# A change to a kernel

A Trainium2 kernel in Tile. Each change is traced through the code before it is run; then its result is given, and at the end why.

## The inputs

From the reference program:

~~~python
D_MODEL = 1024
BATCH = 1
SEQ = 1024
DEPTH = 1
MIX_WIDTH = D_MODEL
PLE_DIM = 256
DA_WIDTH = MIX_WIDTH // 2
DA_HEADS = 4
DA_V_DIM = DA_WIDTH // DA_HEADS
DA_HEAD_DIM = DA_V_DIM // 2
ROT_DIM = DA_HEAD_DIM // 4
ROPE_THETA = 500000.0
Q_BLOCK = 128
HG_WIDTH = MIX_WIDTH - DA_WIDTH
HG_HEADS = 4
HG_KEY_DIM = HG_WIDTH // HG_HEADS
HG_VAL_DIM = HG_WIDTH // HG_HEADS
CHUNK = 64
D_FF = 2816
CONV_WIDTH = 3
EPS = 1e-6
IN_SPLIT_SIZES = (
    DA_HEADS * 2 * DA_HEAD_DIM,
    DA_HEADS * 2 * DA_HEAD_DIM,
    DA_HEADS * DA_V_DIM,
    HG_HEADS * HG_KEY_DIM,
    HG_HEADS * HG_KEY_DIM,
    HG_HEADS * HG_KEY_DIM,
    HG_HEADS * HG_VAL_DIM,
    HG_HEADS * HG_VAL_DIM,
)
IN_COLS = sum(IN_SPLIT_SIZES)
IN_SPLIT_POINTS = tuple(int(c) for c in np.cumsum(IN_SPLIT_SIZES)[:-1])
kernel_name = "hybrid_diffattn_hgrn2_convglu_encoder"
_drawn_inputs = setup_inputs
def setup_inputs(seed: int = 0) -> dict:
    key = jax.random.key(seed)
    ks = jax.random.split(key, 24)
    f32 = jnp.float32
    def nrm(k, shape, scale):
        return jax.random.normal(k, shape, f32) * scale
    def gain(k, shape):
        return 1.0 + 0.05 * jax.random.normal(k, shape, f32)
    x = nrm(ks[0], (BATCH, SEQ, D_MODEL), 1.0)
    p = nrm(ks[1], (DEPTH, BATCH, SEQ, PLE_DIM), 1.0)
    offsets = jax.random.randint(ks[2], (BATCH, 1), 0, 1024, dtype=jnp.int32)
    positions = offsets + jnp.arange(SEQ, dtype=jnp.int32)[None, :]
    return {
        "x": x,
        "p": p,
        "positions": positions,
        "norm_mix_g": gain(ks[3], (DEPTH, D_MODEL)),
        "w_in": nrm(ks[4], (DEPTH, D_MODEL, IN_COLS), D_MODEL ** -0.5),
        "lam_q1": nrm(ks[5], (DEPTH, DA_HEAD_DIM), 0.1),
        "lam_k1": nrm(ks[6], (DEPTH, DA_HEAD_DIM), 0.1),
        "lam_q2": nrm(ks[7], (DEPTH, DA_HEAD_DIM), 0.1),
        "lam_k2": nrm(ks[8], (DEPTH, DA_HEAD_DIM), 0.1),
        "da_subln_g": gain(ks[9], (DEPTH, DA_V_DIM)),
        "hg_lb_gamma": gain(ks[10], (2, DEPTH + 1, HG_HEADS * HG_KEY_DIM)),
        "hg_norm_g": gain(ks[11], (DEPTH, HG_VAL_DIM)),
        "w_out": nrm(ks[12], (DEPTH, MIX_WIDTH, D_MODEL), MIX_WIDTH ** -0.5),
        "norm_ffn_g": gain(ks[13], (DEPTH, D_MODEL)),
        "w_ffn_gate": nrm(ks[14], (DEPTH, D_MODEL, D_FF), D_MODEL ** -0.5),
        "w_ffn_up": nrm(ks[15], (DEPTH, D_MODEL, D_FF), D_MODEL ** -0.5),
        "ffn_conv_w": nrm(ks[16], (DEPTH, CONV_WIDTH, D_FF), CONV_WIDTH ** -0.5),
        "ffn_conv_b": nrm(ks[17], (DEPTH, D_FF), 0.02),
        "w_ffn_down": nrm(ks[18], (DEPTH, D_FF, D_MODEL), D_FF ** -0.5),
        "norm_ple_g": gain(ks[19], (DEPTH, D_MODEL)),
        "w_ple": nrm(ks[20], (DEPTH, PLE_DIM, D_MODEL), PLE_DIM ** -0.5),
        "w_ple_gate": nrm(ks[21], (DEPTH, D_MODEL, D_MODEL), D_MODEL ** -0.5),
        "final_norm_g": gain(ks[22], (D_MODEL,)),
    }
def setup_inputs(seed=0):
    import zlib
    import numpy as np
    out = dict(_drawn_inputs(seed))
    spreads = {}
    factors = {'lam_q1': 64.0,
     'lam_k2': 3.056,
     'hg_lb_gamma': 3.796,
     'hg_norm_g': 2.912,
     'ffn_conv_b': 6.298,
     'norm_ple_g': 24.345,
     'da_subln_g': 2.764}
    for name, (base, spread) in spreads.items():
        noise = np.random.default_rng([zlib.crc32(name.encode()), seed]).standard_normal(out[name].shape)
        drawn = base * np.exp(spread * noise) if base else spread * noise
        out[name] = jnp.asarray(drawn.astype(out[name].dtype))
    for name, factor in factors.items():
        out[name] = (out[name] * factor).astype(out[name].dtype)
    return out
~~~

## The kernel

This version passes the check below. Parts that the changes do not touch are left out, as marked.

~~~python
from contextlib import ExitStack, nullcontext
import numpy as np
import concourse.bass as bass
from concourse import mybir
F32 = mybir.dt.float32
F32R = mybir.dt.float32r
I32 = mybir.dt.int32
U8 = mybir.dt.uint8
AF = mybir.ActivationFunctionType
ALU = mybir.AluOpType
AX = mybir.AxisListType
PSUM = bass.MemoryType.PSUM
P = 128
S = 1024
D = 1024
NS = S // P
EPS = 1e-6
# ... lines 18 to 20 left out
NF = D_FF // P
MAGIC = 12582912.0
SPILLED = (0, 1, 2, 4, 5, 6)
_PI_DIGITS = "3.14159265358979323846264338327950288419716939937510582097494459230781640628620899"
def _turn_parts(scale):
# ... lines 26 to 29 left out
    c1 = round(c * 2**13)
    r = c - Decimal(c1) / 2**13
    c2 = round(r * 2**26)
    r -= Decimal(c2) / 2**26
    return c1 / 2.0**13, c2 / 2.0**26, float(np.float32(float(r)))
def _constants():
    half = 8
# ... lines 37 to 45 left out
    msk[:, 7, :] = np.eye(P, dtype=np.float32)
    return cst, msk
def vw(ap, dims, off=0):
    return bass.AP(ap.tensor, ap.offset + off, [list(ap.ap[0])] + [list(d) for d in dims])
def f32(ap):
    return ap.bitcast(F32)
class Net:
# ... lines 53 to 66 stand in the diff
        self.od = [pool_dram.tile([P, S], F32, name=f"od{i}") for i in range(8)]
        self.md = [pool_dram.tile([P, S], F32, name=f"md{i}") for i in range(NF)]
    def n(self, s):
        self.uid += 1
        return f"{s}{self.uid}"
    def d(self, shape, dt=F32, name="d"):
        return self.pool_d.tile([P] + shape, dt, tag="d", name=self.n(name))
    def w(self, shape, name="w"):
# ... lines 75 to 84 stand in the diff
        return self.psD.tile([P, 512], F32, tag="D", name=self.n("D"))
    def B(self):
        return self.psB.tile([P, 1024], F32, tag="B", name=self.n("B"))
    def Sm(self):
        return self.psS.tile([P, 512], F32, tag="S", name=self.n("S"))
    def split(self, src, mk, lo_eng=None, hi_eng=None):
        nc = self.nc
        hi, lo = mk(), mk()
        self.split_into(hi, lo, src, lo_eng, hi_eng)
        return hi, lo
    def split_into(self, hi, lo, src, lo_eng=None, hi_eng=None):
        nc = self.nc
        if hi_eng is None:
            nc.scalar.activation(hi, src, AF.Copy)
        else:
            hi_eng.tensor_copy(hi, src)
        (lo_eng or nc.vector).tensor_tensor(out=lo, in0=src, in1=f32(hi), op=ALU.subtract)
    def mm3(self, out, terms, new=True):
# ... lines 103 to 110 stand in the diff
        e = self.nc.vector
        y = self.small(k, tag + "y")
        e.tensor_scalar(y.bitcast(I32), vh.bitcast(I32), -0.5, 519526879.0, ALU.mult, ALU.add)
        a = self.small(k, tag + "a")
        for _ in range(3):
# ... lines 116 to 123 left out
    def norm_tile(self, x, gb, tag, out=None, scratch=None):
        nc = self.nc
        xs = out if out is not None else self.c([1024])
        ssq = self.small(1, tag + "q")
        nc.scalar.activation(xs if scratch is None else scratch, x, AF.Square, accum_out=ssq)
        v = self.small(1, tag + "v")
        nc.vector.tensor_scalar(v, ssq, -0.5 / D, -0.5 * EPS, ALU.mult, ALU.add)
        r = self.rsq(v, 1, tag)
        nc.vector.scalar_tensor_tensor(xs, x, r, gb, ALU.mult, ALU.mult)
        return xs
    def new_hT(self):
        return [[[self.d([4, 512], F32R, "hT") for _ in range(2)] for _ in range(2)] for _ in range(2)]
    def put_hT(self, hT, xs, s):
        nc = self.nc
        half, o = s // 4, (s % 4) * 128
        for dg in range(2):
            ps = self.Sm()
            for j in range(4):
                k = dg * 4 + j
                nc.tensor.transpose(ps[:, j * 128:(j + 1) * 128], xs[:, k * 128:(k + 1) * 128], self.ident)
            hi, lo = hT[half][dg]
            pv = ps.rearrange("p (j s) -> p j s", j=4)
            self.split_into(hi[:, :, o:o + 128], lo[:, :, o:o + 128], pv)
    def hT_l(self, hT, k, s):
        hi, lo = hT[s // 4][k // 4]
        o = (s % 4) * 128
        return hi[:, k % 4, o:o + 128], lo[:, k % 4, o:o + 128]
    def hT_r(self, hT, k, half):
        hi, lo = hT[half][k // 4]
        return hi[:, k % 4, :], lo[:, k % 4, :]
    def setup(self):
# ... lines 155 to 157 left out
        self.ident = cst[:, 0:128]
        self.invf = cst[:, 128:136]
        self.gb = self.gb_load("norm_mix_g")
# ... lines 161 to 167 stand in the diff
        self.msk = g.tile([P, 8, P], U8, name="msk")
        mf = self.c([8, P])
        nc.sync.dma_start(out=mf, in_=t["msk"])
# ... lines 171 to 178 left out
        ps = self.Sm()
# ... lines 180 to 183 left out
        self.cb = lambda f: cols[:, 66 + f: 67 + f]
# ... lines 185 to 213 left out
    def setup_rotary(self):
# ... lines 215 to 222 left out
        ps = self.Sm()
# ... lines 224 to 258 left out
        for shift, nm in ((0.25, "cos16"), (0.0, "sin16")):
# ... lines 260 to 268 left out
            self.rot.append(tab)
    def first_norm(self):
        nc = self.nc
        self.hT = self.new_hT()
        x = self.t["x"]
        xts = []
# ... lines 275 to 313 stand in the diff
        t = {}
        def cols(i, name):
            hi, lo = self.wcols(self.t["w_in"][0], 1536 + 512 * i + h * 128)
            yield
            dst = t[i] = self.c([1024], name=name)
            for half in range(2):
                ps = self.D()
                self.mm3(ps, [((hi[:, k, :], lo[:, k, :]), self.hT_r(self.hT, k, half)) for k in range(8)])
                self.nc.vector.tensor_copy(dst[:, half * 512:half * 512 + 512], ps)
# ... lines 323 to 337 left out
    def hg_in_v(self, h, st):
        nc, w, hT = self.nc, self.t["w_in"][0], self.hT
        wp = self.wpair(w, 3072 + h * 128, 3584 + h * 128)
        yield
        v, gs = self.c([8, 128], name="v"), self.c([8, 128], name="gs")
        for s2 in range(4):
# ... lines 344 to 349 left out
            nc.scalar.activation(v[:, o2, :], pv[:, :, 0, :], AF.Copy)
            nc.scalar.activation(gs[:, o2, :], pv[:, :, 1, :], AF.Copy)
            yield 5.2
        sg = self.c([8, 128], name="sg")
        nc.scalar.activation(sg, gs, AF.Sigmoid)
        nc.gpsimd.tensor_tensor(out=gs, in0=gs, in1=sg, op=ALU.mult)
        st.extend([v, gs])
    def hgrn(self, h, st):
        nc = self.nc
# ... lines 359 to 365 stand in the diff
        ps = self.B()
        for c in range(8):
            sl = slice(c * 128, c * 128 + 128)
            nc.tensor.matmul(ps[:, sl], kd[:, sl], q[:, sl], start=True, stop=True)
# ... lines 370 to 372 left out
        for l in range(7):
# ... lines 374 to 377 left out
            X = self.c2([1024], name="X")
# ... lines 379 to 436 left out
        oT = self.oT[4 + h] = (self.c2 if 4 + h in SPILLED else self.c)([1024], name="oT")
# ... lines 438 to 451 left out
        for half in range(2):
# ... lines 453 to 458 left out
    def da_v(self, hp, out):
        nc, w = self.nc, self.t["w_in"][0]
        wp = self.wpair(w, 1024 + hp * 256, 1024 + hp * 256 + 128)
        yield
        v = [self.c([8, 128], name="v") for _ in range(2)]
        for s2 in range(4):
            ps = self.D()
            for j in range(2):
                s = s2 * 2 + j
                self.mm3(ps[:, j * 256:(j + 1) * 256], [(self.hT_l(self.hT, k, s), wp[k]) for k in range(8)])
            pv = ps.rearrange("p (j z c) -> p j z c", j=2, z=2)
            for z in range(2):
# ... lines 471 to 479 stand in the diff
            ps = self.D()
            for j in range(2):
                s = s2 * 2 + j
                self.mm3(ps[:, j * 256:(j + 1) * 256], [(self.hT_l(self.hT, k, s), wp[k]) for k in range(8)])
            pv = ps.rearrange("p (s z c) -> p s z c", s=2, z=2)
            o = slice(2 * (s2 % 2), 2 * (s2 % 2) + 2)
            nc.scalar.activation(qk[s2 // 2][:, o, 0, :], pv[:, :, 0, :], AF.Copy, scale=0.125)
            nc.scalar.activation(qk[s2 // 2][:, o, 1, :], pv[:, :, 1, :], AF.Copy)
            yield 5.2
        tmp = self.c([2, 2, 4, 4, 16])
        for half in range(2):
            t = qk[half]
            X = vw(t, [[256, 4], [64, 4], [1, 16]])
            tm = tmp[:, half]
            for i in range(2):
                nc.gpsimd.tensor_tensor(out=tm[:, i], in0=X, in1=vw(self.rot[i], [[16, 4], [0, 4], [1, 16]], half * 64),
                                        op=ALU.mult)
            nc.vector.tensor_tensor(out=vw(t, [[256, 4], [64, 4], [1, 8]]), in0=tm[:, 0, :, :, 0:8],
                                    in1=tm[:, 1, :, :, 8:16], op=ALU.subtract)
            nc.vector.tensor_tensor(out=vw(t, [[256, 4], [64, 4], [1, 8]], 8), in0=tm[:, 0, :, :, 8:16],
                                    in1=tm[:, 1, :, :, 0:8], op=ALU.add)
        yield "late"
        for z in range(2):
            hi, lo = self.c([1024], F32R, "qkT"), self.c([1024], F32R, "qkT")
            for half in range(2):
                ps = self.D() if mk is None else self.Sm()
                for j in range(4):
                    nc.tensor.transpose(ps[:, j * 128:(j + 1) * 128], qk[half][:, j, z, :], self.ident)
                sl = slice(half * 512, half * 512 + 512)
                self.split_into(hi[:, sl], lo[:, sl], ps)
            if h >= 1:
                other = self.c([1024], F32R, "qkT")
                A, B = slice(0, 64), slice(64, 128)
                for to, a in ((other[B], hi[B]), (other[A], (hi if z else lo)[B]), (hi[B], (hi if z else lo)[A])):
                    nc.sync.dma_start(out=f32(to), in_=f32(a))
                out.append((hi, other, lo))
            else:
                out.append((hi, lo))
        yield 1.8
    def attn(self, h, qkT, v):
# ... lines 520 to 522 left out
        oT = self.oT[h] = (self.c2 if h in SPILLED else self.c)([1024], name="oT")
# ... lines 524 to 595 left out
        fin_norm(1)
        yield 0.0
# ... lines 598 to 615 stand in the diff
        self.mm3(ps, [((sp[k][0][:, sl], sp[k][1][:, sl]), wp[k]) for k in range(4)])
        xs = self.xr[s][:, n * 512:n * 512 + 512]
        self.nc.vector.tensor_tensor(out=xs, in0=ps, in1=xs, op=ALU.add)
    def out_a(self):
        wp = self.wout(0, 0)
        yield
        sp = []
        for k in range(4):
# ... lines 624 to 633 stand in the diff
        for n in range(2):
            for s in range(NS):
                self.out_piece(s, n, wp, sp)
                yield 2.6
            if n == 0:
                wp = self.wout(0, 1)
    def w2(self, shape, dt=F32R):
        return self.pool_w2.tile([P] + shape, dt, tag="w2", name=self.n("w2"))
    def ct(self, shape, dt=F32, name="ct"):
        return self.pool_ct.tile([P] + shape, dt, tag="ct", name=self.n(name))
    def wf(self, shape):
        return self.pool_w.tile([P] + shape, F32, tag="w", name=self.n("wf"))
    def out_b(self):
# ... lines 647 to 653 stand in the diff
        mkr = lambda: self.raw([4, 256])
        self.ahead = []
        self.pin = None
        for s in range(NS):
            if s % 4 == 0:
                sl = slice(s * 128, s * 128 + 512)
# ... lines 660 to 674 stand in the diff
            if s:
# ... lines 676 to 688 stand in the diff
        else:
            parts = []
            for k0 in (0, 2):
                if name == "t4" and k0 == 0:
                    t = self.d([2, 2, 512], F32R, "T")
                    parts.append((k0, 2, t[:, 0], t[:, 1]))
                else:
                    mk = self.ct if name == "t3" else self.c
                    parts.append((k0, 2, mk([2, 512], F32R, "T"), mk([2, 512], F32R, "T")))
        self.T[name] = parts
    def t_put(self, name, src, o, lo_eng):
        for k0, nk, hi, lo in self.T[name]:
            self.split_into(hi[:, :, o:o + 128], lo[:, :, o:o + 128], src[:, k0:k0 + nk, :], lo_eng)
    def t_k(self, name, k):
        for k0, nk, hi, lo in self.T[name]:
            if k0 <= k < k0 + nk:
                return hi[:, k - k0, :], lo[:, k - k0, :]
    def put_T(self, y, s):
# ... lines 707 to 745 left out
        for i in range(2):
            k = slice(2 * i, 2 * i + 2)
            p.tensor_tensor(out=t4[:, k, :], in0=b21[i], in1=t2[:, k, :], op=ALU.subtract)
# ... lines 749 to 752 left out
    def load_x(self):
        nc, t = self.nc, self.t
# ... lines 755 to 761 stand in the diff
            gb = self.c([1024], name="gb")
# ... lines 763 to 774 stand in the diff
        raws = raws or self.s_raw(w, c0, mk)
        a11, a12, a21, a22 = [raws[i][:, :, j * 128:j * 128 + 128] for j in range(2) for i in range(2)]
        src = dict(a11=a11, a12=a12, a22=a22)
        def get(name):
            if name == "s2":
                pin = self.pin
                z12, z34 = [self.w2([2, 4, 128], F32) for _ in range(2)]
                s1, s2, s3, s4 = z12[:, 0], z12[:, 1], z34[:, 0], z34[:, 1]
                with self.after(pin):
# ... lines 784 to 795 left out
    def unit(self, w, j, banks, mk, done, early=False, raws=None):
        nc, v = self.nc, self.nc.vector
        get = self.s_ops(w, j * 256, mk, raws)
        def mult(bank, sn, tn, new):
            st = get(sn)
            self.mm3(bank, [((st[:, 0, k, :], st[:, 1, k, :]), self.t_k(tn, k)) for k in range(4)], new)
        mu = self.c([2, 512], name="mu")
        m1, u = mu[:, 0], mu[:, 1]
        bk = banks()
        mult(bk[0], "a11", "b11", True)
        nc.scalar.activation(m1, bk[0], AF.Copy)
        yield
# ... lines 808 to 814 stand in the diff
            m2()
            yield
        mult(bk[1], "s2", "t2", True)
        v.tensor_tensor(out=u, in0=m1, in1=bk[1], op=ALU.add)
        yield
        mult(bk[3], "s3", "t3", True)
        v.tensor_tensor(out=c22, in0=u, in1=bk[3], op=ALU.add)
        yield
        mult(bk[2], "s1", "t1", True)
        v.tensor_tensor(out=c22, in0=c22, in1=bk[2], op=ALU.add)
        yield
        if not early:
            m2()
            yield
        mult(bk[2], "s4", "b22", False)
        v.tensor_tensor(out=c12, in0=u, in1=bk[2], op=ALU.add)
        done("c12", out, None)
        yield
        mult(bk[3], "a22", "t4", False)
        v.tensor_tensor(out=c21, in0=u, in1=bk[3], op=ALU.add)
# ... lines 835 to 842 stand in the diff
        nc, v = self.nc, self.nc.vector
        c = self.c([1024], name="cv")
        nc.scalar.activation(c, a, AF.Identity, bias=self.cb(f), scale=self.cw(1, f))
# ... lines 846 to 849 left out
    def gate_done(self, j):
        def f(what, out, bank):
            if what == "c11":
                self.nc.scalar.activation(out[0][:, 0:512], bank, AF.Copy)
            else:
                self.conv(2 * j + int(what == "c2"), out[int(what == "c2")])
        return f
    def up_done(self, j, early=False):
        nc = self.nc
        def f(what, out, bank):
            k = int(what == "c2")
            if what == "c11":
                if early:
                    nc.scalar.activation(out[0][:, 0:512], bank, AF.Copy)
                else:
                    nc.vector.tensor_tensor(out=out[0][:, 0:512], in0=self.gates[2 * j][:, 0:512], in1=bank, op=ALU.mult)
                return
# ... lines 867 to 873 stand in the diff
        mkr, mkw = lambda: self.raw([4, 256]), lambda: self.w2([4, 256], F32)
# ... lines 875 to 882 stand in the diff
            self.run(self.ahead[1])
        self.pin = None
        self.loads = la, self.down_b(0)
    def op_of(self, src, lo_eng):
        t = self.d([2, 2, 512], F32R, "op")
        self.split_into(t[:, 0], t[:, 1], src, lo_eng)
        return t
# ... lines 890 to 896 stand in the diff
            r = self.c([2, 512], name="mb")
            for k in range(2):
                self.nc.sync.dma_start(out=r[:, k, :], in_=self.md[f0 + 2 * j + k][:, i * 512:i * 512 + 512])
            return r
        b11, a11 = self.down_w(f0, 0, 0, self.raw([2, 512])), ab(0, 0)
        a21, a22, a12 = ab(1, 0), ab(1, 1), ab(0, 1)
        return b11, self.down_w(f0, 1, 0, self.raw([2, 512])), a11, a21, a22, a12
    def down_b(self, f0):
        return [self.down_w(f0, i, 1, self.w2([2, 512], F32)) for i in range(2)]
    def down_chunk(self, f0, acc, loads=None):
        nc, v, p = self.nc, self.nc.vector, self.nc.gpsimd
        (b11, b21, a11, a21, a22, a12), (b12, b22) = loads or (self.down_a(f0), self.down_b(f0))
        def new(a, b, op, e):
# ... lines 910 to 912 left out
        def mult(bank, s, tt, new):
            for i in range(4):
                sl = slice(i * 128, i * 128 + 128)
# ... lines 916 to 926 left out
        X, Y = kinds
# ... lines 928 to 956 left out
    def down(self):
# ... lines 958 to 964 left out
        self.xr = []
        for i in range(8):
            xt = (self.ct if i < 2 else self.c)([1024], name="x")
            nc.sync.dma_start(out=xt, in_=self.xd[i])
            self.xr.append(xt)
# ... lines 970 to 972 left out
    def ple_w(self):
        nc, w = self.nc, self.t["w_ple_gate"][0]
        self.wg = [[None] * 8 for _ in range(2)]
        i = 0
# ... lines 977 to 985 stand in the diff
    def ple(self):
        nc, t, v = self.nc, self.t, self.nc.vector
        f0 = NF - 2
        wd = self.t["w_ffn_down"][0]
        wps = [self.wrows(wd, f0 * P, n * 512, 2) for n in range(2)]
# ... lines 991 to 1018 stand in the diff
                    self.mm3(psg[:, ns], [((hi[:, k, :], lo[:, k, :]), self.wg[n][k]) for k in range(8)])
                    if n == 1:
                        tr = mid()
                emb(tr)
                nc.scalar.activation(sg, psg, AF.Sigmoid)
                for n in range(2):
                    ns = slice(n * 512, n * 512 + 512)
                    v.tensor_tensor(out=sg[:, ns], in0=sg[:, ns], in1=psp[n], op=ALU.mult)
                v.tensor_tensor(out=xs, in0=xs, in1=sg, op=ALU.add)
                y = self.norm_tile(xs, gbf, "n1", sg)
# ... lines 1029 to 1057 stand in the diff
            pT = self.c([2, 2, 128], F32R, "pT")
            self.split_into(pT[:, 0], pT[:, 1], ps[:, 0:256].rearrange("p (k s) -> p k s", k=2))
            return pT
        def prep(s):
            xs = self.xr[s]
            for n in range(0 if s >= 4 else 1, 2):
                nc.gpsimd.tensor_tensor(out=xs[:, n * 512:n * 512 + 512], in0=xs[:, n * 512:n * 512 + 512],
                                        in1=self.acc(s % 4), op=ALU.add)
            mh = self.c([2, 2, 128], F32R, "mh")
            for k in range(2):
                self.split_into(mh[:, 0, k, :], mh[:, 1, k, :], ms[k][:, s * 128:s * 128 + 128])
            return mh
        def rest(s, mh):
            xs = self.xr[s]
            for n in range(2):
# ... lines 1073 to 1088 stand in the diff
                hi, lo = self.c([8, 128], F32R, "h3"), self.c([8, 128], F32R, "h3")
                hl.extend([hi, lo])
                for dg in range(2):
                    ps = self.Sm()
                    for j in range(4):
                        k = dg * 4 + j
                        tr = nc.tensor.transpose(ps[:, j * 128:(j + 1) * 128], y[:, k * 128:(k + 1) * 128], self.ident)
                    self.split_into(hi[:, dg * 4:dg * 4 + 4, :], lo[:, dg * 4:dg * 4 + 4, :],
# ... lines 1097 to 1102 left out
            prev = (s, hl, pT)
        gate(*prev)
    def run(self, g):
        for _ in g:
            pass
    def build(self):
        tc = self.tc
        self.oT = [None] * 8
        self.gates = {}
        with tc.tile_pool(name="xa", bufs=8) as px:
# ... lines 1113 to 1115 left out
            qk = [[] for _ in range(4)]
            st = [[] for _ in range(4)]
            def stream(items):
                items = list(items)
                ready = set()
                def load(i):
                    while i < len(items) and isinstance(items[i], str):
                        i += 1
# ... lines 1124 to 1130 stand in the diff
                            yield g
                        else:
                            marks.append(g)
                        continue
# ... lines 1135 to 1147 stand in the diff
            def filler():
                items = []
                for h in range(4):
                    items += self.hg_in(h, st[h]) + ["hq%d" % h, self.hg_in_v(h, st[h]), "hv%d" % h]
                    if h == 1:
                        items.append(self.da_v(1, v))
                    if h < 3:
                        items += [self.da_qk(h + 1, qk[h + 1]), "da%d" % (h + 1)]
# ... lines 1156 to 1163 stand in the diff
                yield 0.0
                for _ in range(4):
                    next(a)
                    yield next(b)
# ... lines 1168 to 1171 left out
            for _ in range(2):
                next(norm)
                next(fst)
            next(norm)
            for i in range(4):
                next(norm)
                next(norm)
                if i == 2:
# ... lines 1180 to 1185 stand in the diff
                while t > 0:
                    c = next(f, mark)
                    if c == mark:
# ... lines 1189 to 1191 left out
            for h in range(4):
                at = self.attn(h, qk[h], v[h])
# ... lines 1194 to 1197 left out
                for c in hg:
# ... lines 1199 to 1202 left out
                    if c is TAIL and h == 3:
                        fill("x")
                if h < 3:
                    fill("da%d" % (h + 1))
                    fill(None, (15.6, 10, 10)[h])
                else:
# ... lines 1209 to 1215 stand in the diff
def tile_net(ctx, tc, t):
    Net(ctx, tc, t).build()
_INS = ["x", "p", "positions", "norm_mix_g", "w_in", "lam_q1", "lam_k1", "lam_q2", "lam_k2", "da_subln_g",
        "hg_lb_gamma", "hg_norm_g", "w_out", "norm_ffn_g", "w_ffn_gate", "w_ffn_up", "ffn_conv_w", "ffn_conv_b",
        "w_ffn_down", "norm_ple_g", "w_ple", "w_ple_gate", "final_norm_g"]
# ... lines 1221 to 1237 left out
~~~

## The check

Each version is built for the chip and then run in the instruction-level simulator with its race detector on. The run must end, and the outputs must be finite and agree with the reference within bounds. A version can fail by a data race, a semaphore race, a deadlock, NaN or inf, wrong values, a read of memory that it has not written, or a refusal by the build. The simulator fills memory that was never written with NaN and refuses most reads of bytes that still belong to an earlier tile. Tile gives a tile its slot at its first write; tiles of one tag take their slots in the order in which the code first writes them, while other ready work may be reordered; a deadlock over slots is found when the kernel is built. The race detector takes semaphore waits and drains, with what follows from them, as order. Queue order serves between TensorE's matmuls and transposes, except in the row-tile case below; on another engine it does not order a compute instruction's write after an earlier compute instruction's read, whatever the distance. It also counts as data races, when nothing orders them, two engines on one PSUM bank and 32-partition quadrant, reads included; two matmuls from different row tiles of one tiling mode into one bank and quadrant; and two Pool instructions in which different Q7 cores both read or both write the same 16 partitions, the cores being counted from each operand's start partition. A wait on an engine's compute instruction covers its earlier compute instructions. Most reads of SBUF or PSUM bytes last written under another tensor's name are refused, padding included.

## Change 1, to the kernel above

~~~diff
--- before.py
+++ after.py
@@ -53,14 +53,17 @@
     def __init__(self, ctx, tc, t):
         self.ctx, self.tc, self.nc, self.t = ctx, tc, tc.nc, t
         self.uid = 0
+        self.stores = []
+        self.prev, self.serial, self.lag = None, 1, 2
         g = self.g = ctx.enter_context(tc.tile_pool(name="g", bufs=1))
         self.psD = ctx.enter_context(tc.tile_pool(name="psD", bufs=2, space=PSUM))
         self.psB = ctx.enter_context(tc.tile_pool(name="psB", bufs=2, space=PSUM))
+        self.psE = ctx.enter_context(tc.tile_pool(name="psE", bufs=4, space=PSUM))
         self.psS = ctx.enter_context(tc.tile_pool(name="psS", bufs=2, space=PSUM))
         self.pool_d = ctx.enter_context(tc.tile_pool(name="d", bufs=9))
         self.pool_w = ctx.enter_context(tc.tile_pool(name="w", bufs=6))
-        self.pool_raw = ctx.enter_context(tc.tile_pool(name="raw", bufs=2))
-        self.pool_c = ctx.enter_context(tc.tile_pool(name="c", bufs=16))
+        self.pool_raw = ctx.enter_context(tc.tile_pool(name="raw", bufs=3))
+        self.pool_c = ctx.enter_context(tc.tile_pool(name="c", bufs=15))
         self.pool_s = ctx.enter_context(tc.tile_pool(name="s", bufs=4))
         pool_dram = ctx.enter_context(tc.tile_pool(name="dram", bufs=1, space=bass.MemoryType.DRAM))
         self.xd = [pool_dram.tile([P, D], F32, name=f"xd{i}") for i in range(NS)]
@@ -75,10 +78,19 @@
         return self.pool_w.tile([P] + shape, F32R, tag="w", name=self.n(name))
     def raw(self, shape):
         return self.pool_raw.tile([P] + shape, F32, tag="raw", name=self.n("raw"))
+    def full(self, pool, tag, shape, dt, name, **kw):
+        t = pool.tile([P, 1024], dt, tag=tag, name=self.n(name), **kw)
+        n = int(np.prod(shape))
+        if n < 1024:
+            t = t[:, 0:n]
+        if len(shape) == 1:
+            return t
+        d = "abcdef"[:len(shape)]
+        return t.rearrange("p (%s) -> p %s" % (" ".join(d), " ".join(d)), **dict(zip(d, shape)))
     def c(self, shape, dt=F32, name="c"):
-        return self.pool_c.tile([P] + shape, dt, tag="c", name=self.n(name))
+        return self.full(self.pool_c, "c", shape, dt, name)
     def c2(self, shape, dt=F32, name="e"):
-        return self.pool_c2.tile([P] + shape, dt, tag="c2", name=self.n(name))
+        return self.full(self.pool_c2, "c2", shape, dt, name)
     def small(self, k, tag="sm", dt=F32, bufs=4):
         return self.pool_s.tile([P, k], dt, tag=f"{tag}{k}", name=self.n(tag), bufs=bufs)
     def D(self):
@@ -103,8 +115,17 @@
         n = len(terms)
         for i, ((ah, al), (bh, bl)) in enumerate(terms):
             for j, (a, b) in enumerate(((ah, bh), (ah, bl), (al, bh))):
-                self.nc.tensor.matmul(out, a, b, start=new and i == 0 and j == 0, stop=i == n - 1 and j == 2,
+                m = self.nc.tensor.matmul(out, a, b, start=new and i == 0 and j == 0, stop=i == n - 1 and j == 2,
                                       skip_group_check=not new)
+        return m.ins
+    def store(self, out, in_):
+        self.stores.append(self.nc.sync.dma_start(out=out, in_=in_).ins)
+    def load(self, out, in_, free=False):
+        n = self.lag
+        with self.after(self.prev if self.prev is not None else self.stores[-n] if len(self.stores) >= n and not free else None):
+            i = self.nc.sync.dma_start(out=out, in_=in_).ins
+        if self.serial:
+            self.prev = i
     def after(self, i):
         return self.tc.issue_after(i) if i is not None else nullcontext()
     def rsq(self, vh, k, tag):
@@ -161,7 +182,7 @@
         z = self.small(P, "warm", bufs=1)
         nc.gpsimd.memset(z, 0.0)
         ps = self.Sm()
-        for _ in range(40):
+        for _ in range(18):
             nc.tensor.matmul(ps[:, 0:128], z, z, start=True, stop=True)
     def setup2(self):
         nc, t, g = self.nc, self.t, self.g
@@ -275,39 +296,43 @@
         def load(n):
             for s in range(len(xts), min(n, NS)):
                 xts.append(self.c2([1024], name="x"))
-                nc.sync.dma_start(out=xts[s], in_=x[0, s * P:(s + 1) * P, :])
+                self.load(out=xts[s], in_=x[0, s * P:(s + 1) * P, :])
         for n in (1, 2, 4):
             load(n)
             yield 0.0
         for s in range(NS):
-            self.norm_tile(xts[s], self.gb, "n1", xts[s], self.B())
-            self.put_hT(self.hT, xts[s], s)
+            with self.tc.high_priority(offset=200):
+                self.norm_tile(xts[s], self.gb, "n1", xts[s], self.B())
+                self.put_hT(self.hT, xts[s], s)
             if s % 2:
                 load(s + 7)
             yield 1.0
     def wcols(self, w, c0, n=128):
-        nc = self.nc
+        hi, lo = self.w([8, n]), self.w([8, n])
         raw = self.raw([8, n])
-        nc.sync.dma_start(out=raw, in_=w[:, c0:c0 + n].rearrange("(k p) c -> p k c", p=P))
-        return self.split(raw, lambda: self.w([8, n]), self.nc.gpsimd)
-    def wpair(self, w, ca, cb, mk=None, mkr=None):
-        nc = self.nc
+        self.load(out=raw, in_=w[:, c0:c0 + n].rearrange("(k p) c -> p k c", p=P), free=True)
+        self.split_into(hi, lo, raw, self.nc.gpsimd)
+        return hi, lo
+    def wpair(self, w, ca, cb, mk=None, first_eng=None):
         out = []
         for kg in range(2):
-            raw = self.raw([4, 2, 128]) if mkr is None else mkr()
+            mk = mk or (lambda: self.w([4, 256]))
+            hi, lo = mk(), mk()
+            raw = self.raw([4, 256])
             for j, c0 in enumerate((ca, cb)):
-                nc.sync.dma_start(out=raw[:, :, j, :],
-                                  in_=w[kg * 512:(kg + 1) * 512, c0:c0 + 128].rearrange("(k p) c -> p k c", p=P))
-            hi, lo = self.split(raw.rearrange("p k j c -> p k (j c)"), mk or (lambda: self.w([4, 256])), self.nc.gpsimd)
+                self.load(out=raw[:, :, j * 128:(j + 1) * 128],
+                                       in_=w[kg * 512:(kg + 1) * 512, c0:c0 + 128].rearrange("(k p) c -> p k c", p=P), free=True)
+            self.split_into(hi, lo, raw, self.nc.gpsimd if kg or first_eng is None else first_eng)
             out += [(hi[:, k, :], lo[:, k, :]) for k in range(4)]
         return out
-    def wrows(self, w, r0, c0, nk, mk=None, mkr=None, lo_eng=None):
-        nc = self.nc
+    def wrows(self, w, r0, c0, nk, mk=None, lo_eng=None):
         out = []
         for kp in range(0, nk, 2):
-            raw = mkr() if mkr else self.raw([2, 512])
-            nc.sync.dma_start(out=raw, in_=w[r0 + kp * P:r0 + (kp + 2) * P, c0:c0 + 512].rearrange("(k p) c -> p k c", p=P))
-            hi, lo = self.split(raw, mk or (lambda: self.w([2, 512])), lo_eng or self.nc.gpsimd)
+            mk = mk or (lambda: self.w([2, 512]))
+            hi, lo = mk(), mk()
+            raw = self.raw([2, 512])
+            self.load(out=raw, in_=w[r0 + kp * P:r0 + (kp + 2) * P, c0:c0 + 512].rearrange("(k p) c -> p k c", p=P))
+            self.split_into(hi, lo, raw, lo_eng or self.nc.gpsimd)
             out += [(hi[:, k, :], lo[:, k, :]) for k in range(2)]
         return out
     def hg_in(self, h, st):
@@ -359,7 +384,7 @@
         K, F, q = st[:3]
         kd = self.c2([1024], name="kd")
         nc.gpsimd.tensor_tensor(out=kd, in0=K[0], in1=K[1], op=ALU.add)
-        Y = self.d([2, 1024], name="Y")
+        Y = self.pool_d.tile([P, 2, 1024], F32, tag="Y", name=self.n("Y"), bufs=1)
         for z in range(2):
             nc.vector.tensor_tensor(out=Y[:, 1 - z, :], in0=F[z], in1=q, op=ALU.mult)
         A = self.c2([8, 128], name="A")
@@ -471,9 +496,9 @@
                 nc.scalar.activation(v[z][:, 2 * s2:2 * s2 + 2, :], pv[:, :, z, :], AF.Copy)
             yield 5.2
         out[2 * hp:2 * hp + 2] = v
-    def da_qk(self, h, out, mk=None, mkr=None):
+    def da_qk(self, h, out, mk=None):
         nc, w = self.nc, self.t["w_in"][0]
-        wp = self.wpair(w, h * 128, 512 + h * 128, mk, mkr)
+        wp = self.wpair(w, h * 128, 512 + h * 128, mk, self.nc.gpsimd if mk is None else self.nc.vector)
         yield
         qk = [self.c([4, 2, 128], name="qk") for _ in range(2)]
         for s2 in range(4):
@@ -598,18 +623,22 @@
         fin_tr(1)
         yield 0.4
         self.spill(h)
-    def wout(self, r0, n, mk=None, mkr=None, lo_eng=None):
-        return self.wrows(self.t["w_out"][0], r0, n * 512, 4, mk, mkr, lo_eng)
+    def wout(self, r0, n, mk=None, lo_eng=None):
+        return self.wrows(self.t["w_out"][0], r0, n * 512, 4, mk, lo_eng)
     def spill(self, i):
         if i in SPILLED:
-            self.nc.sync.dma_start(out=self.od[i], in_=self.oT[i])
+            self.store(out=self.od[i], in_=self.oT[i])
             self.oT[i] = None
-    def head(self, i, sl):
-        if self.oT[i] is not None:
-            return self.oT[i][:, sl]
-        t = self.c([sl.stop - sl.start], name="oh")
-        self.nc.sync.dma_start(out=t, in_=self.od[i][:, sl])
-        return t
+    def head(self, t, i, sl):
+        for o in range(0, sl.stop - sl.start, 512):
+            hi, lo = t[:, 0, o:o + 512], t[:, 1, o:o + 512]
+            if self.oT[i] is None:
+                if o == 0:
+                    raw = self.raw([sl.stop - sl.start])
+                    self.load(out=raw, in_=self.od[i][:, sl])
+                self.split_into(hi, lo, raw[:, o:o + 512])
+            else:
+                self.split_into(hi, lo, self.oT[i][:, sl.start + o:sl.start + o + 512])
     def out_piece(self, s, n, wp, sp):
         ps = self.D()
         sl = slice(s * 128, s * 128 + 128)
@@ -624,10 +653,7 @@
             if k == 3:
                 yield "heads"
             t = self.d([2, 1024], F32R, name="osp")
-            src = self.head(k, slice(0, 1024))
-            for half in range(2):
-                sl = slice(half * 512, half * 512 + 512)
-                self.split_into(t[:, 0, sl], t[:, 1, sl], src[:, sl])
+            self.head(t, k, slice(0, 1024))
             sp.append((t[:, 0, :], t[:, 1, :]))
         self.load_x()
         yield "x"
@@ -647,7 +673,7 @@
         nc = self.nc
         gb = self.gb_load("norm_ffn_g", self.wf([1024]))
         wps = [self.wout(512, 0, lo_eng=nc.vector),
-               self.wout(512, 1, lambda: self.w2([2, 512]), lambda: self.c([2, 512], name="raw"))]
+               self.wout(512, 1, lambda: self.w2([2, 512]))]
         sp = None
         self.T = {}
         wg, wu = self.t["w_ffn_gate"][0], self.t["w_ffn_up"][0]
@@ -660,15 +686,15 @@
                 sp = []
                 for k in range(4):
                     o = self.c([2, 512], F32R, "osp")
-                    self.split_into(o[:, 0, :], o[:, 1, :], self.head(4 + k, sl))
+                    self.head(o, 4 + k, sl)
                     sp.append(o)
             for n in range(2):
                 ps = self.D()
                 cs = slice((s % 4) * 128, (s % 4) * 128 + 128)
-                self.mm3(ps, [((sp[k][:, 0, cs], sp[k][:, 1, cs]), wps[n][k]) for k in range(4)])
+                self.out_mm = self.mm3(ps, [((sp[k][:, 0, cs], sp[k][:, 1, cs]), wps[n][k]) for k in range(4)])
                 xs = self.xr[s][:, n * 512:n * 512 + 512]
                 nc.vector.tensor_tensor(out=xs, in0=ps, in1=xs, op=ALU.add)
-            nc.sync.dma_start(out=self.xd[s], in_=self.xr[s])
+            self.store(out=self.xd[s], in_=self.xr[s])
             self.norm_tile(self.xr[s], gb, "n1", self.xr[s], self.B())
             if s == 7:
                 raws = self.s_raw(wu, 0, lambda: self.c([4, 256]))
@@ -676,13 +702,18 @@
                 self.put_T(self.xr[s - 1], s - 1)
             if s == 4:
                 self.ahead.append(self.unit(wg, 0, self.banks_ds, mkr, self.gate_done(0), True))
-            if s >= 5 and s < 7:
+            if s in (5, 7):
                 next(self.ahead[0])
         b = self.unit(wu, 0, self.banks_b, None, self.up_done(0, True), True, raws)
         self.ahead.append(b)
         next(b)
         self.put_T(self.xr[7], 7)
         next(b)
+        u = self.unit(wg, 1, self.banks_ds, None, self.gate_done(1), True,
+                      self.s_raw(wg, 256, lambda: self.w2([4, 256], F32)))
+        next(u)
+        next(u)
+        self.more = [u]
     def t_new(self, name):
         if name in ("b11", "b21", "b22", "t1"):
             parts = [(0, 4, self.d([4, 512], F32R, "T"), self.d([4, 512], F32R, "T"))]
@@ -755,7 +786,7 @@
         self.xr = []
         for i in range(8):
             xt = self.c([1024], name="x")
-            nc.sync.dma_start(out=xt, in_=t["x"][0, i * 128:(i + 1) * 128, :])
+            self.load(out=xt, in_=t["x"][0, i * 128:(i + 1) * 128, :])
             self.xr.append(xt)
     def gb_load(self, name, gb=None):
         if gb is None:
@@ -763,12 +794,15 @@
         a = self.t[name]
         if len(a.shape) == 1:
             a = a.rearrange("(o d) -> o d", o=1)
-        self.nc.scalar.dma_start(out=gb, in_=a.to_broadcast([P, D]))
+        if self.stores:
+            self.load(out=gb, in_=a.to_broadcast([P, D]))
+        else:
+            self.nc.scalar.dma_start(out=gb, in_=a.to_broadcast([P, D]))
         return gb
     def s_raw(self, w, c0, mk):
         raws = [mk(), mk()]
         for i in range(2):
-            self.nc.sync.dma_start(out=raws[i], in_=w[i * 512:(i + 1) * 512, c0:c0 + 256].rearrange("(k p) c -> p k c", p=P))
+            self.load(out=raws[i], in_=w[i * 512:(i + 1) * 512, c0:c0 + 256].rearrange("(k p) c -> p k c", p=P))
         return raws
     def s_ops(self, w, c0, mk, raws=None):
         nc, v, p = self.nc, self.nc.vector, self.nc.gpsimd
@@ -808,7 +842,7 @@
         out = [self.c([1024], name="ag") for _ in range(2)]
         c11, c12, c21, c22 = [out[f][:, n * 512:n * 512 + 512] for f in range(2) for n in range(2)]
         def m2():
-            with self.after(self.turned if raws is not None and 1 else None):
+            with self.after(self.out_mm if raws is None and early else None):
                 mult(bk[0], "a12", "b21", False)
             done("c11", out, bk[0])
         if early:
@@ -835,8 +869,7 @@
         done("c2", out, None)
         yield
     def banks_b(self):
-        a, b = self.B(), self.B()
-        return [a[:, 0:512], a[:, 512:1024], b[:, 0:512], b[:, 512:1024]]
+        return [self.psE.tile([P, 512], F32, tag="E", name=self.n("E")) for _ in range(4)]
     def banks_ds(self):
         return [self.D(), self.D(), self.Sm(), self.Sm()]
     def conv(self, f, a):
@@ -867,7 +900,7 @@
             h = slice(0, 1024) if early or k else slice(512, 1024)
             g = self.gates[2 * j + k][:, h]
             nc.gpsimd.tensor_tensor(out=out[k][:, h], in0=out[k][:, h], in1=g, op=ALU.mult)
-            nc.sync.dma_start(out=self.md[2 * j + k], in_=out[k])
+            self.store(out=self.md[2 * j + k], in_=out[k])
         return f
     def up(self):
         wg, wu = self.t["w_ffn_gate"][0], self.t["w_ffn_up"][0]
@@ -875,8 +908,12 @@
         for j in range(NF // 2):
             if j:
                 self.pin = None
-                self.ahead = [self.unit(wg, j, self.banks_ds, mkr, self.gate_done(j)),
-                              self.unit(wu, j, self.banks_b, mkw, self.up_done(j))]
+                self.ahead = self.more
+                self.more = []
+                if len(self.ahead) < 1:
+                    self.ahead.append(self.unit(wg, j, self.banks_ds, mkr, self.gate_done(j)))
+                if len(self.ahead) < 2:
+                    self.ahead.append(self.unit(wu, j, self.banks_b, mkw, self.up_done(j)))
             self.run(self.ahead[0])
             if j == NF // 2 - 1:
                 la = self.down_a(0)
@@ -890,7 +927,7 @@
     def down_w(self, f0, i, j, r):
         w = self.t["w_ffn_down"][0]
         r0 = (f0 + 2 * i) * P
-        self.nc.sync.dma_start(out=r, in_=w[r0:r0 + 256, j * 512:j * 512 + 512].rearrange("(k p) c -> p k c", p=P))
+        self.load(out=r, in_=w[r0:r0 + 256, j * 512:j * 512 + 512].rearrange("(k p) c -> p k c", p=P))
         return r
     def down_a(self, f0):
         def ab(i, j):
@@ -977,9 +1014,10 @@
         for n in range(2):
             for kp in range(4):
                 t = self.d([2, 2, 512], F32R, "wg")
+                r0 = kp * 2 * P
                 raw = self.raw([2, 512])
-                r0 = kp * 2 * P
-                nc.sync.dma_start(out=raw, in_=w[r0:r0 + 2 * P, n * 512:n * 512 + 512].rearrange("(k p) c -> p k c", p=P))
+                self.load(out=raw,
+                          in_=w[r0:r0 + 2 * P, n * 512:n * 512 + 512].rearrange("(k p) c -> p k c", p=P))
                 self.split_into(t[:, 0], t[:, 1], raw, nc.gpsimd if kp % 2 else nc.vector)
                 for k in range(2):
                     self.wg[n][kp * 2 + k] = (t[:, 0, k, :], t[:, 1, k, :])
@@ -991,28 +1029,30 @@
         ms = []
         for k in range(2):
             m = self.c([1024], name="m")
-            nc.sync.dma_start(out=m, in_=self.md[f0 + k])
+            self.load(out=m, in_=self.md[f0 + k])
             ms.append(m)
         self.ple_w()
         gb3 = self.gb_load("norm_ple_g", self.wf([1024]))
         gbf = self.gb_load("final_norm_g", self.wf([1024]))
         wp = []
         for n in range(2):
+            hi, lo = self.w2([2, 512]), self.w2([2, 512])
             raw = self.raw([2, 512])
-            nc.sync.dma_start(out=raw, in_=t["w_ple"][0][:, n * 512:n * 512 + 512].rearrange("(k p) c -> p k c", p=P))
-            wp.append(self.split(raw, lambda: self.w2([2, 512]), nc.gpsimd))
+            self.load(out=raw, in_=t["w_ple"][0][:, n * 512:n * 512 + 512].rearrange("(k p) c -> p k c", p=P))
+            self.split_into(hi, lo, raw, nc.gpsimd)
+            wp.append((hi, lo))
         def gate(s, hl, pT, mid=None):
             hi, lo = hl
             last = s == NS - 1
-            psg = self.B()
+            psg = None if last else self.B()
             psp = [self.D() for _ in range(2)]
             sg = self.c([1024])
             xs = self.xr[s]
             def emb(tr):
                 for n in range(2):
-                  with self.tc.issue_after(tr) if tr is not None and n >= 1 else nullcontext():
-                    self.mm3(psp[n], [((pT[:, 0, k, :], pT[:, 1, k, :]), (wp[n][0][:, k, :], wp[n][1][:, k, :]))
-                                      for k in range(2)])
+                    with self.after(tr if n else None):
+                        self.mm3(psp[n], [((pT[:, 0, k, :], pT[:, 1, k, :]), (wp[n][0][:, k, :], wp[n][1][:, k, :]))
+                                          for k in range(2)])
             if not last:
                 for n in range(2):
                     ns = slice(n * 512, n * 512 + 512)
@@ -1029,29 +1069,29 @@
                 nc.sync.dma_start(out=t["out"][0, s * P:(s + 1) * P, :], in_=y)
                 return
             emb(None)
-            parts = ((0, 512), (512, 768), (768, 1024))
             q = self.small(3, "fin")
-            for i, (c0, c1) in enumerate(parts):
-                ns = slice(c0, c1)
-                self.mm3(psg[:, ns], [((hi[:, k, :], lo[:, k, :]),
-                                       tuple(a[:, c0 % 512:c0 % 512 + c1 - c0] for a in self.wg[c0 // 512][k]))
-                                      for k in range(8)])
-                nc.scalar.activation(sg[:, ns], psg[:, ns], AF.Sigmoid)
-                v.tensor_tensor(out=sg[:, ns], in0=sg[:, ns], in1=psp[c0 // 512][:, c0 % 512:c0 % 512 + c1 - c0],
-                                op=ALU.mult)
+            for i, (c0, c1) in enumerate(((0, 512), (512, 768), (768, 1024))):
+                ns, half, o = slice(c0, c1), c0 // 512, slice(c0 % 512, c0 % 512 + c1 - c0)
+                ps = self.psE.tile([P, 512], F32, tag="E", name=self.n("E"))
+                self.mm3(ps[:, 0:c1 - c0], [((hi[:, k, :], lo[:, k, :]), tuple(a[:, o] for a in self.wg[half][k]))
+                                            for k in range(8)])
+                nc.scalar.activation(sg[:, ns], ps[:, 0:c1 - c0], AF.Sigmoid)
+                v.tensor_tensor(out=sg[:, ns], in0=sg[:, ns], in1=psp[half][:, o], op=ALU.mult)
                 v.tensor_tensor(out=xs[:, ns], in0=xs[:, ns], in1=sg[:, ns], op=ALU.add)
                 nc.scalar.activation(sg[:, ns], xs[:, ns], AF.Square, accum_out=q[:, i:i + 1])
+                v.tensor_tensor(out=xs[:, ns], in0=xs[:, ns], in1=gbf[:, ns], op=ALU.mult)
+                if i == 1:
+                    v.tensor_scalar(q[:, 0:1], q[:, 0:1], q[:, 1:2], D * EPS, ALU.add, ALU.add)
             r = self.small(1, "finr")
-            v.tensor_reduce(r, q, AX.X, ALU.add)
-            v.tensor_scalar(r, r, -0.5 / D, -0.5 * EPS, ALU.mult, ALU.add)
+            v.tensor_scalar(r, q[:, 2:3], q[:, 0:1], -0.5 / D, ALU.add, ALU.mult)
             r = self.rsq(r, 1, "fin")
-            for n, eng in ((0, nc.sync), (1, nc.scalar)):
-                ns = slice(n * 512, n * 512 + 512)
-                v.scalar_tensor_tensor(sg[:, ns], xs[:, ns], r, gbf[:, ns], ALU.mult, ALU.mult)
-                eng.dma_start(out=t["out"][0, s * P:(s + 1) * P, ns], in_=sg[:, ns])
+            v.tensor_scalar(sg[:, 0:512], xs[:, 0:512], r, None, ALU.mult)
+            nc.sync.dma_start(out=t["out"][0, s * P:(s + 1) * P, 0:512], in_=sg[:, 0:512])
+            nc.scalar.activation(sg[:, 512:1024], xs[:, 512:1024], AF.Copy, scale=r)
+            nc.scalar.dma_start(out=t["out"][0, s * P:(s + 1) * P, 512:1024], in_=sg[:, 512:1024])
         def emb_T(s):
             pr = self.c([256], name="pr")
-            nc.sync.dma_start(out=pr, in_=t["p"][0, 0, s * 128:(s + 1) * 128, :])
+            self.load(out=pr, in_=t["p"][0, 0, s * 128:(s + 1) * 128, :])
             ps = self.Sm()
             for k in range(2):
                 nc.tensor.transpose(ps[:, k * 128:(k + 1) * 128], pr[:, k * 128:(k + 1) * 128], self.ident)
@@ -1073,16 +1113,14 @@
                 ps = self.D()
                 self.mm3(ps, [((mh[:, 0, k, :], mh[:, 1, k, :]), wps[n][k]) for k in range(2)])
                 v.tensor_tensor(out=xs[:, n * 512:n * 512 + 512], in0=ps, in1=xs[:, n * 512:n * 512 + 512], op=ALU.add)
-        mhs, pTs, done = [], [], 0
+        mhs, done = [], 0
         for s in range(NS):
-            while len(mhs) < min(s + 1 + 3, NS):
+            while len(mhs) < min(s + 4, NS):
                 mhs.append(prep(len(mhs)))
-            while done < min(s + 1 + 2, NS):
+            while done < min(s + 3, NS):
                 rest(done, mhs[done])
                 done += 1
-            while len(pTs) < min(s + 1 + 0, NS):
-                pTs.append(emb_T(len(pTs)))
-            pT = pTs[s]
+            pT = emb_T(s)
             y = self.norm_tile(self.xr[s], gb3, "n1")
             hl = []
             def turn():
@@ -1124,7 +1162,7 @@
                     if i < len(items) and i not in ready:
                         ready.add(i)
                         next(items[i])
-                late, n, marks, nl = None, 0.0, [], 0
+                late, n, marks = None, 0.0, []
                 for i, g in enumerate(items):
                     if isinstance(g, str):
                         if late is None:
@@ -1135,13 +1173,13 @@
                     load(i)
                     for c in g:
                         if c == "late":
-                            late, n, nl = g, 0.0, nl + 1
+                            late, n = g, 0.0
                             break
                         yield c
                         load(i + 1)
                         if late is not None and isinstance(c, float):
                             n += c
-                            if n >= (13, 13, 13)[nl - 1]:
+                            if n >= 13:
                                 yield from late
                                 yield from marks
                                 late, marks = None, []
@@ -1156,8 +1194,7 @@
                 return stream(items + [self.out_a()])
             def first():
                 a = self.da_v(0, v)
-                b = self.da_qk(0, qk[0], lambda: self.c([4, 256], F32R, "w"),
-                               lambda: self.c([4, 2, 128], name="raw"))
+                b = self.da_qk(0, qk[0], lambda: self.c([4, 256], F32R, "w"))
                 next(a)
                 yield 0.0
                 next(b)
@@ -1180,6 +1217,7 @@
                     self.setup2()
                 next(fst)
             self.run(norm)
+            self.serial, self.prev = 0, None
             self.run(fst)
             f = filler()
             def fill(mark=None, t=1e9):
@@ -1209,7 +1247,9 @@
                     fill()
         with tc.tile_pool(name="xb", bufs=4) as pw2, tc.tile_pool(name="xt", bufs=4) as pct:
             self.pool_w2, self.pool_ct = pw2, pct
+            self.lag = 6
             self.out_b()
+            self.lag = 6
             self.up()
             self.down()
             self.ple()
~~~

### Trace

1. Hunks in order.
- `__init__`: adds `self.stores`, `prev/serial/lag` and a new PSUM pool `psE` with `bufs=4`; raw goes from 2 to 3 bufs, c from 16 to 15.
- `full`: makes every `c` and `c2` tile `[P, 1024]` and returns a view of the wanted shape.
- `mm3` returns its last instruction; `store` and `load` wrap sync DMAs, with `issue_after` edges on the sync queue.
- The warm-up count goes from 40 to 18. The x loads go through `load`, and the first norm gets high priority.
- `wcols`, `wpair` and `wrows` call the tile constructors for hi and lo before raw and drop `mkr`.
- `hgrn`: `Y` moves from tag "d" to its own tag "Y" in `pool_d`, `bufs=1`, shape `[P, 2, 1024]` F32.
- `da_qk`, `wout`, `spill`, `head`, `out_a`, `out_b`: raw staging, and a unit for j=1 begun early.
- `banks_b`: four `[P, 512]` tiles of tag "E" instead of two "B" tiles. `up` uses `self.more`.
- `ple`: loads, the last gate in three "E" tiles, new final norm arithmetic, and `emb_T(s)` called directly. `stream`, `first` and `build` get small edits; `lag` becomes 6.

2. PSUM space. Does the new pool fit beside the old ones? The lines are `self.psD = ... bufs=2, space=PSUM`, `self.psB = ... bufs=2, space=PSUM`, the added `self.psE = ... bufs=4, space=PSUM`, and `self.psS = ... bufs=2, space=PSUM`. All four are entered on `ctx`, so they stay open for the whole kernel.
- Tag D: `[P, 512]` F32 is 2048 bytes, one bank; 2 slots give 2 banks.
- Tag B: `[P, 1024]` F32 is 4096 bytes, two banks; 2 slots give 4 banks.
- Tag E: `[P, 512]` F32 is one bank; 4 slots give 4 banks.
- Tag S: `[P, 512]` F32 is one bank; 2 slots give 2 banks.
The old sum is 2 + 4 + 2 = 8 banks, 16384 bytes. The new sum is 2 + 4 + 4 + 2 = 12 banks, 24576 bytes. The Trainium skill's PSUM page gives 8 banks of 2 KiB per partition, 16 KiB in all. The excess is 4 banks.

3. Could tag B have lost its users, so that its slots take no space? `def B(self): return self.psB.tile([P, 1024], F32, tag="B", ...)` is unchanged. `first_norm` still passes `self.B()` as scratch, `hgrn` still has `ps = self.B()`, `out_b` has `self.norm_tile(self.xr[s], gb, "n1", self.xr[s], self.B())`, and `gate` has `psg = None if last else self.B()`. Tag B is live from the first norm to the last stage. Tag E is used in `banks_b` and in the last gate. Neither pool closes between, so nothing printed lets E take B's banks. Two pools are separate slot sets; by default only tiles of one tag share slots.

4. Could D or S have become unused? `banks_ds` returns `[self.D(), self.D(), self.Sm(), self.Sm()]`, `put_hT` takes `self.Sm()`, and the last gate takes `psp = [self.D() for _ in range(2)]`. Both are needed. The 12 banks stand.

5. SBUF: does the new tag fit? During the `xa` pool, per partition in bytes:
- tag d: `[4, 512]` F32R is 8192; 9 slots are 73728.
- tag Y: 2 × 1024 × 4 = 8192; 1 slot, new: 8192.
- tag w: `[8, 128]` or `[4, 256]` is 4096; 6 slots are 24576.
- tag raw: `[8, 128]`, `[4, 256]` or `[2, 512]` is 4096; 3 slots are 12288.
- tag c: `[P, 1024]` is 4096; 15 slots are 61440.
- `xa`: `bufs=8`. The line naming it `pool_c2` is left out; if it holds tag c2 at 4096, that is 32768.
The sum is 73728 + 8192 + 24576 + 12288 + 61440 + 32768 = 212992 bytes, exactly 208 KiB. The old sum on the same count is 204800. Raw and c trade one slot each, so the growth is the 8192 of Y. The SBUF page gives about 208 KiB usable after the descriptor scratch. On top come pool `g` (`msk` alone is 8 × 128 U8 = 1024 bytes, and the ident and invf columns of `cst` are at least 136 × 4 = 544) and the `s` tags, among them the warm tile of 512 bytes. That exceeds 212992 by at least 2 KiB.

6. How firm is that? The `xa` binding is on an unseen line, and the usable figure is approximate. In the second phase `xb` with 4 slots and `xt` with 4 slots of 4096 again give 32768; `pool_w2, self.pool_ct = pw2, pct` is printed there, with tiles such as `w2([2, 512])`. Y sits in `pool_d`, which is open throughout, so the same 212992 plus g and s appears without the unseen line. This is a second space overrun, less sharp than the PSUM one.

7. Remaining places. In `full`, is the rearrange legal? `c([4, 2, 128])` gives n = 1024 and "p (a b c) -> p a b c" with sizes 4, 2, 128; `tmp` with `[2, 2, 4, 4, 16]` is 1024 as well. `pr` with `[256]` slices `t[:, 0:256]` and returns at once. These close.

8. `load` keeps `i` local and sets `self.prev` only while serial. With `lag` 2 the `self.stores[-n]` access is guarded by `len(self.stores) >= n`. An edge to an earlier store on the same queue points backward, so it makes no cycle by itself.

9. `head`: `raw` is created at `o == 0` and read at both offsets. In `out_b` the slice has 512 columns and raw is `[512]`, so one trip is made. `t[:, 0, o:o + 512]` on `o` of shape `[2, 512]` is in range.

10. Final norm: q0 + q1 + D·EPS goes into `q[:, 0:1]`, then (q2 + that) × (-0.5/D) gives -0.5·(mean + EPS), which is what `rsq` took before. Multiplying xs by gbf comes after the Square. The arithmetic holds.

11. `up`: at j = 1 `self.more` holds the gate unit already advanced twice; the up unit is appended. `m2` with `early` and `raws` given uses no edge; `self.out_mm` is set before any use in `out_b`. No fault is seen here.

12. Weighing: the first thing met is pool allocation at build time. Four PSUM pools open together need 12 banks of 8, on every schedule, and SBUF is over by a small amount as well. No run is reached. The forecast is a refusal by the build for lack of space, with the PSUM overrun as the certain ground.

Verdict before the run: the build refuses it (chance of passing: 4 in 100).

### Result

The version passed the check.

## Why change 1 passed

A near version was refused by the build:

~~~text
ValueError: only gpsimd can initiate dmas that cast (dtypes that differ, or float32r to float32r), but attempted to cast in_=AP(tensor=DRamTensorHandle(name='in_w_in', shape=VecI64([1, 1024, 4096]), dtype=dt.float32r, base_partition=0, manual_sbuf_range=None, manual_base_name=None, donated_from=None), offset=1024, ap=[[4096, 128], [524288, 4], [1, 128]], const_val=None, runtime_checks=(), dep_tracking_offset=None) to out=AP(tensor=Tile(name='w14_164', shape=VecI64([128, 4, 256]), dtype=dt.float32r, base_partition=0, manual_sbuf_range=None, manual_base_name=None, donated_from=None), offset=0, ap=[[1024, 128], [256, 4], [1, 128]], const_val=None, runtime_checks=(), dep_tracking_offset=None)
[cut]
~~~

From that version to this one (the hunks that bear on the fault; 6 others are left out):

~~~diff
--- before.py
+++ after.py
@@ -119,12 +119,7 @@
                                       skip_group_check=not new)
         return m.ins
-    def split_loaded(self, hi, lo, eng=None):
-        self.nc.scalar.activation(hi, f32(lo), AF.Copy)
-        (eng or self.nc.vector).tensor_tensor(out=lo, in0=f32(lo), in1=f32(hi), op=ALU.subtract)
     def store(self, out, in_):
         self.stores.append(self.nc.sync.dma_start(out=out, in_=in_).ins)
     def load(self, out, in_, free=False):
-        if out.dtype == F32R:
-            in_ = in_.bitcast(F32R)
         n = self.lag
         with self.after(self.prev if self.prev is not None else self.stores[-n] if len(self.stores) >= n and not free else None):
@@ -323,8 +319,9 @@
             mk = mk or (lambda: self.w([4, 256]))
             hi, lo = mk(), mk()
+            raw = self.raw([4, 256])
             for j, c0 in enumerate((ca, cb)):
-                self.load(out=lo[:, :, j * 128:(j + 1) * 128],
+                self.load(out=raw[:, :, j * 128:(j + 1) * 128],
                                        in_=w[kg * 512:(kg + 1) * 512, c0:c0 + 128].rearrange("(k p) c -> p k c", p=P), free=True)
-            self.split_loaded(hi, lo, self.nc.gpsimd if kg or first_eng is None else first_eng)
+            self.split_into(hi, lo, raw, self.nc.gpsimd if kg or first_eng is None else first_eng)
             out += [(hi[:, k, :], lo[:, k, :]) for k in range(4)]
         return out
~~~

The DMA page states the deciding rule: a DMA that casts must be issued from GpSimd, and a float32r destination always casts because a float32r source is read as float32. The builder's message agrees, naming "float32r to float32r".

The near version's `load` held `in_ = in_.bitcast(F32R)` and its `wpair` wrote `out=lo[:, :, j * 128:(j + 1) * 128]`, an F32R tile, on the sync queue. The refused pair is printed: `in_w_in` at offset 1024 into `w14_164` of shape `[128, 4, 256]`. Offset 1024 fits `da_v(0, v)`, whose `wpair` starts at column `1024 + hp * 256`.

Here `raw = self.raw([4, 256])` is F32, the weight is F32, and `load` no longer bitcasts, so no cast remains. `split_into` then makes hi with `nc.scalar.activation(hi, src, AF.Copy)` and lo by a subtract, on compute engines.

The other exposed place is PSUM: the maximum slots of tags D, B, E and S total 12 banks of 8. The pass shows they are not all held at once. The printed uses suit that: B serves `norm_tile` scratch, `hgrn` and the non-last gates, E serves `banks_b` and the last gate. That banks are handed out by live tiles is likely; the near run, refused at a DMA, does not test it.

On a chip. No chip run of this version is shown, and a pass in the simulator leaves that open.

The trace in hindsight. Step 2 is the false step. It multiplied `bufs` by tile size for every open pool and took the 12 banks as held from start to end. Step 3 added "nothing printed lets E take B's banks". The printed uses could have been laid in time: in `out_b` the last `self.B()` scratch is traced before `banks_b` is used, and in `gate` `psg = None if last else self.B()` keeps the last E tiles from needing a new B tile.

Steps 5 and 6 add correctly to 212992, but treat Y as reserved throughout, and step 5 takes about 208 KiB as a hard limit, though step 6 calls that figure approximate. Y, written in `hgrn` only, is in the passing version, so neither alleged overrun refused it. Step 4's "12 banks stand" falls with step 2. Step 3's "Tag B is live from the first norm to the last stage" does not follow from separate uses with gaps between them, and step 12's refusal falls with these steps.

No step checked dtypes in the rewritten loads; step 9 looked only at ranges in `head`. The F32 `raw` tile shows that `wpair` closes.

To carry over. When a change reroutes loads that feed float32r tiles, check the source and destination dtype of each DMA on the sync queue. When it adds a PSUM pool under Tile with `auto_bufs=True`, compare which tags are live together before treating the sum of all `bufs` as a refusal.
